# A change to a kernel

A Trainium2 kernel in Tile for eight cores. Each change is traced through the code before it is run; then its result is given, and at the end why.

## The inputs

From the reference program:

~~~python
D_MODEL = 1024
BATCH = 1
SEQ = 512
DEPTH = 1
CHUNK = 64
D_CONV = 1024
CONV_WIDTH = 3
HEAD_DIM = 64
N_HEADS = 16
D_ATT = N_HEADS * HEAD_DIM
Q_BLOCK = 128
N_GROUPS = 4
EXPERTS_PER_GROUP = 8
N_EXPERTS = N_GROUPS * EXPERTS_PER_GROUP
TOP_K = 2
D_EXPERT = 512
MOE_BLOCK = 256
EPS = 1e-6
SPLITS = (D_CONV, D_CONV, D_CONV, D_ATT, D_ATT, D_ATT, N_HEADS, D_MODEL, D_MODEL)
D_IN_PROJ = sum(SPLITS)
kernel_name = "hybrid_conv_fox_hiermoe_block"
_drawn_inputs = setup_float32
def setup_float32(seed: int = 0) -> dict:
    key = jax.random.key(0)
    ks = jax.random.split(key, 20)
    f32 = jnp.float32
    nrm = lambda k, shape, fan: jax.random.normal(k, shape, f32) * (fan ** -0.5)
    return {
        "x": jax.random.normal(ks[0], (BATCH, SEQ, D_MODEL), f32),
        "norm_mix_g": 1.0 + 0.02 * jax.random.normal(ks[1], (D_MODEL,), f32),
        "w_in": nrm(ks[2], (D_MODEL, D_IN_PROJ), D_MODEL),
        "conv_w": nrm(ks[3], (CONV_WIDTH, D_CONV), CONV_WIDTH),
        "conv_b": 0.01 * jax.random.normal(ks[4], (D_CONV,), f32),
        "b_forget": jax.random.uniform(ks[5], (N_HEADS,), f32, 1.0, 6.0),
        "w_conv_out": nrm(ks[6], (D_CONV, D_MODEL), D_CONV),
        "w_att_out": nrm(ks[7], (D_ATT, D_MODEL), D_ATT),
        "w_out": nrm(ks[8], (D_MODEL, D_MODEL), D_MODEL),
        "norm_ffn_g": 1.0 + 0.02 * jax.random.normal(ks[9], (D_MODEL,), f32),
        "w_router_group": nrm(ks[10], (D_MODEL, N_GROUPS), D_MODEL),
        "w_router_expert": nrm(ks[11], (N_GROUPS, D_MODEL, EXPERTS_PER_GROUP), D_MODEL),
        "w_e_gate": nrm(ks[12], (N_EXPERTS, D_MODEL, D_EXPERT), D_MODEL),
        "w_e_up": nrm(ks[13], (N_EXPERTS, D_MODEL, D_EXPERT), D_MODEL),
        "w_e_down": nrm(ks[14], (N_EXPERTS, D_EXPERT, D_MODEL), D_EXPERT),
        "norm_final_g": 1.0 + 0.02 * jax.random.normal(ks[15], (D_MODEL,), f32),
    }
def setup_float32(seed=0):
    import zlib
    import numpy as np
    out = dict(_drawn_inputs(seed))
    spreads = {}
    factors = {'conv_b': 4.929, 'norm_final_g': 2.864}
    for name, (base, spread) in spreads.items():
        noise = np.random.default_rng([zlib.crc32(name.encode()), seed]).standard_normal(out[name].shape)
        drawn = base * np.exp(spread * noise) if base else spread * noise
        out[name] = __import__('jax').numpy.asarray(drawn.astype(out[name].dtype))
    for name, factor in factors.items():
        out[name] = (out[name] * factor).astype(out[name].dtype)
    return out
def setup_inputs():
    return {k: jnp.asarray(v).astype(jnp.bfloat16) for k, v in setup_float32(0).items()}
~~~

## The kernel

This version passes the check below.

~~~python
import concourse.bass as bass
from concourse import mybir
from concourse.kernels.custom_comms.mesh import (
    tile_mesh_allgather_device,
    tile_mesh_alltoall_device,
)
from concourse.replica_groups import get_cc_xor_peer_info
from concourse.kernels.custom_comms.operand import DstId, remote_transfer
ALL = ("core_a", "core_b", "hbm")
G8 = [list(range(8))]
BF = mybir.dt.bfloat16
F32 = mybir.dt.float32
ALU = mybir.AluOpType
ACT = mybir.ActivationFunctionType
AX = mybir.AxisListType
S = 512
D = 1024
EPS = 1e-6
C = 64
COL = {"cb": 0, "cc": 1024, "cu": 2048, "q": 3072, "k": 4096, "v": 5120, "f": 6144, "gc": 6160, "ga": 7184}
def input_shard_spec():
    return {
        "conv_w": (None, ALL),
        "conv_b": (ALL,),
        "b_forget": (ALL,),
    }
def kernel(tc, ins, outs):
    nc = tc.nc
    V, A, P, T, Y = nc.vector, nc.scalar, nc.gpsimd, nc.tensor, nc.sync
    pid = nc.sync.partition_id()
    x = ins["x"]
    w_in = ins["w_in"]
    from contextlib import ExitStack
    ctx = ExitStack()
    cst = ctx.enter_context(tc.sbuf_pool(name="cst", bufs=1))
    ps = ctx.enter_context(tc.psum_pool(name="ps", bufs=1))
    turn = [0]
    def mm_tile(shape, dt=F32, tag=None, bufs=None):
        if tag is None:
            turn[0] = (turn[0] + 1) % 5
            tag, bufs = ("mm", 3) if turn[0] < 3 else ("pj", 2)
        return ps.tile(shape, dt, tag=tag, bufs=bufs, name=tag)
    wg = [cst.tile([128, 8, 512], BF, name=f"wg{e}") for e in range(4)]
    wu = [cst.tile([128, 8, 512], BF, name=f"wu{e}") for e in range(4)]
    w_co = cst.tile([128, 8, 512], BF, name="w_co")
    w_ao = cst.tile([128, 8, 512], BF, name="w_ao")
    w_o = cst.tile([128, 4, 1024], BF, name="w_o")
    wd = [cst.tile([128, 4, 1024], BF, name=f"wd{e}")[:] for e in range(2)]
    wd += [w[:].rearrange("p (a b) c -> p a (b c)", b=2) for w in (w_ao, w_co)]
    r1 = cst.tile([128, 8, 128], BF, name="r1")
    rg = cst.tile([128, 4, 256], BF, name="rg")
    r2 = cst.tile([128, 8, 128], BF, name="r2")
    xrcv = cst.tile([128, 512], BF, name="xrcv")
    x_own = cst.tile([128, 512], BF, name="x_own")
    g2b = cst.tile([128, 512], BF, name="g2b")
    gfb = cst.tile([128, 512], BF, name="gfb")
    wrg = cst.tile([128, 2, 4, 4], BF, name="wrg")
    wre = cst.tile([128, 4, 2, 4, 8], BF, name="wre")
    wr = cst.tile([128, 2, 4, 36], BF, name="wr")
    x1 = cst.tile([128, 512], F32, name="x1")
    h2all = cst.tile([128, 8, 512], BF, name="h2all")
    wl = cst.tile([128, 8, 4], BF, name="wl")
    zer = cst.tile([128, 512], BF, name="zer")
    bfg = cst.tile([128, 2], BF, name="bfg")
    P.dma_start(out=bfg[:], in_=ins["b_forget"][:].partition_broadcast(128))
    gv = cst.tile([1, 2, D], BF, name="gv")
    P.dma_start(out=gv[:, 0, :], in_=ins["norm_ffn_g"][:].unsqueeze(0))
    P.dma_start(out=gv[:, 1, :], in_=ins["norm_final_g"][:].unsqueeze(0))
    ident = cst.tile([128, 128], BF, name="ident")
    cmask = cst.tile([128, 128], BF, name="cmask")
    pm = cst.tile([128, 128], F32, name="pm")
    utri = cst.tile([64, 2, 64], BF, name="utri")
    ones = cst.tile([128, 128], BF, name="ones")
    iota = cst.tile([128, 64, 4], BF, name="iota")
    utriF = cst.tile([128, 128], F32, name="utriF")
    onesF = cst.tile([128, 128], F32, name="onesF")
    V.memset(zer[:], 0.0)
    def warm(n, after=None):
        with ExitStack() as es:
            if after is not None:
                es.enter_context(tc.issue_after(after.ins))
            wt = mm_tile([128, 512])
            for _ in range(n):
                T.matmul(wt[:], lhsT=zer[:, 0:128], rhs=zer[:], start=True, stop=True)
    P.memset(ident[:], 0.0)
    P.affine_select(out=ident[:], in_=ident[:], compare_op=ALU.not_equal, fill=1.0, base=0, pattern=[[-1, 128]], channel_multiplier=1)
    P.memset(cmask[:], 0.0)
    P.affine_select(out=cmask[:], in_=cmask[:], compare_op=ALU.is_ge, fill=-1e30, base=0, pattern=[[-1, 128]], channel_multiplier=1)
    V.memset(ones[:], 1.0)
    P.affine_select(out=utri[:], in_=ones[0:64, :].rearrange("p (a b) -> p a b", a=2), compare_op=ALU.is_gt, fill=0.0, base=0, pattern=[[0, 2], [1, 64]], channel_multiplier=-1)
    P.iota(iota[:], pattern=[[1, 64], [0, 4]], base=1, channel_multiplier=0, allow_small_or_imprecise_dtypes=True)
    V.memset(onesF[:], 1.0)
    P.affine_select(out=utriF[:], in_=onesF[:], compare_op=ALU.is_ge, fill=0.0, base=0, pattern=[[1, 128]], channel_multiplier=-1)
    identh = cst.tile([128, 128], BF, name="identh")
    P.tensor_scalar(out=identh[:], in0=ident[:], scalar1=0.5, scalar2=None, op0=ALU.mult)
    slot = cst.tile([128, 1], F32, name="slot")
    for h in range(2):
        P.iota(slot[h * 64 : h * 64 + 64, :], pattern=[[0, 1]], base=1, channel_multiplier=1, allow_small_or_imprecise_dtypes=True)
    epst = cst.tile([128, 1], F32, name="epst")
    V.memset(epst[:], EPS)
    for h in range(2):
        P.tensor_tensor(out=pm[:, h * 64 : h * 64 + 64], in0=ident[:, 0:64], in1=ident[:, 64:128], op=ALU.add)
    p1c = ExitStack()
    p1 = p1c.enter_context(tc.sbuf_pool(name="p1", bufs=1))
    pre = p1.tile([128, 4, 2], F32, name="pre")
    V.memset(pre[:, 0, :], 0.0)
    asm = p1.tile([128, 4, 2, 67], BF, name="asm")
    V.memset(asm[:], 0.0)
    A.preload_act_table_set("natural_log_exp_and_others")
    xs = []
    for j in range(4):
        t = p1.tile([128, D], BF, name=f"xs{j}")
        Y.dma_start(out=t[:], in_=x[0, j * 128 : (j + 1) * 128, :])
        xs.append(t)
    rows = p1.tile([12, 128], BF, name="rows")
    A.dma_start(out=rows[0:8, :], in_=ins["norm_mix_g"][:].rearrange("(k p) -> k p", p=128))
    A.dma_start(out=rows[8:11, :], in_=ins["conv_w"][:, :])
    A.dma_start(out=rows[11:12, :], in_=ins["conv_b"][:].unsqueeze(0))
    P.dma_start(out=wrg[:], in_=ins["w_router_group"][:, :].rearrange("(h p c) n -> p h c n", h=2, c=4))
    for g in range(4):
        P.dma_start(out=wre[:, g, :, :, :], in_=ins["w_router_expert"][g].rearrange("(h p c) n -> p h c n", h=2, c=4))
    P.tensor_copy(out=wr[:, :, :, 0:4], in_=wrg[:])
    for g in range(4):
        P.tensor_copy(out=wr[:, :, :, 4 + 8 * g : 12 + 8 * g], in_=wre[:, g, :, :, :])
    wv = p1.tile([128, 8, 130], BF, name="wv")
    def wslice(name, n=128):
        return w_in[:, bass.ds(pid * n + COL[name], n)].rearrange("(k p) c -> p k c", p=128)
    def small_loads():
        for h in range(2):
            hs = slice(h * 64, (h + 1) * 64)
            hc = slice(h * 512, (h + 1) * 512)
            Y.dma_start(out=x_own[hs, :], in_=x[0, bass.ds(pid * 64, 64), hc])
    Y.dma_start(out=wv[:, :, 0:128], in_=wslice("v"))
    Y.dma_start(out=wv[:, :, 128:130], in_=wslice("f", 2))
    wb = {}
    for nm in ["q", "k", "cc", "cu", "cb"]:
        wb[nm] = p1.tile([128, 8, 128], BF, name=f"w_{nm}")
        Y.dma_start(out=wb[nm][:], in_=wslice(nm))
    wgt = p1.tile([128, 8, 256], BF, name="wgt")
    Y.dma_start(out=wgt[:], in_=w_in[:, bass.ds(pid * 64 + (pid % 4) * 448 + COL["gc"], 256)].rearrange("(k p) c -> p k c", p=128))
    for i in range(2):
        wb[f"g{i}"] = wgt[:, :, i * 128 : i * 128 + 128]
    small_loads()
    half = (pid % 2) * 512
    chunks = []
    def mine(nm, e):
        return ins[nm][bass.ds(pid * 4 + e, 1), :, :].squeeze(0)
    def add_w(t, src, kt, step):
        v = src.rearrange("(k p) c -> p k c", p=128)
        for k in range(0, kt, step):
            chunks.append((t[:, k : k + step, :], v[:, k : k + step, :]))
    add_w(w_ao, ins["w_att_out"][:, bass.ds(half, 512)], 8, 2)
    add_w(w_co, ins["w_conv_out"][:, bass.ds(half, 512)], 8, 2)
    add_w(w_o, ins["w_out"][bass.ds(half, 512), :], 4, 1)
    for e in range(4):
        add_w(wg[e], mine("w_e_gate", e), 8, 2)
        add_w(wu[e], mine("w_e_up", e), 8, 2)
    for nh in range(2):
        for e in range(4):
            for h in range(2):
                cs = slice(h * 512 + nh * 256, h * 512 + nh * 256 + 256)
                chunks.append((wd[e][:, :, cs], mine("w_e_down", e)[:, cs].rearrange("(k p) c -> p k c", p=128)))
    paced = []
    def sync_dep(d, on):
        tc.add_manual_dep(
            d.ins,
            on.ins.name,
            mybir.DependencyInfo(mybir.DependencyClass.Sync, mybir.DependencyReason.DATA),
            reason="pace",
        )
    def feed(n, *gates):
        for i in range(n):
            if not chunks:
                return
            o, src = chunks.pop(0)
            d = Y.dma_start(out=o, in_=src)
            if len(paced) >= 4:
                sync_dep(d, paced[-4])
            for g in gates:
                sync_dep(d, g)
            paced.append(d)
    feed(21)
    warm(8)
    rp = mm_tile([128, 12], BF, tag="sm", bufs=1)
    lrp = T.transpose(rp[:], rows[:], ident[0:12, 0:12])
    colf = p1.tile([128, 12], F32, name="colf")
    V.tensor_copy(out=colf[:], in_=rp[:])
    cwf = colf[:, 8:12]
    warm(2, lrp)
    def spread(i, out, after):
        with tc.issue_after(after.ins):
            gp = mm_tile([128, 512])
            for h in range(2):
                T.matmul(gp[h * 64 : h * 64 + 64, :], lhsT=ones[0:1, 0:64], rhs=gv[:, i, h * 512 : h * 512 + 512], start=True, stop=True)
        A.copy(out=out[:], in_=gp[:])
    v_sb = p1.tile([128, 4, 128], BF, name="v_sb")
    f_sb = p1.tile([128, 4, 2], F32, name="f_sb")
    def vf(j):
        vp = mm_tile([128, 130])
        for k in range(8):
            T.matmul(vp[:], lhsT=xT[:, k, j * 128 : (j + 1) * 128], rhs=wv[:, k, :], start=(k == 0), stop=(k == 7))
        A.copy(out=v_sb[:, j, :], in_=vp[:, 0:128])
        V.tensor_tensor(out=f_sb[:, j, :], in0=vp[:, 128:130], in1=bfg[:], op=ALU.add)
    xT = p1.tile([128, 8, S], BF, name="xT")
    for j in range(4):
        sq = p1.tile([128, D], BF, tag="sq", bufs=2, name="sq")
        st = p1.tile([128, 3], F32, tag="st", bufs=4, name="st")
        if j == 1:
            V.scalar_tensor_tensor(out=sq[:], in0=xs[j][:], scalar=1.0, in1=xs[j][:], op0=ALU.mult, op1=ALU.mult, accum_out=st[:, 0:1])
        else:
            A.activation(out=sq[:], in_=xs[j][:], func=ACT.Square, accum_out=st[:, 0:1])
        A.activation(out=st[:, 1:2], in_=st[:, 0:1], func=ACT.Ln, scale=1.0 / D, bias=epst[:, 0:1])
        A.activation(out=st[:, 2:3], in_=st[:, 1:2], func=ACT.Exp, scale=-0.5)
        xn = p1.tile([128, D], BF, tag="xn", bufs=2, name="xn")
        V.tensor_scalar(out=xn[:], in0=xs[j][:], scalar1=st[:, 2:3], scalar2=None, op0=ALU.mult)
        tp = mm_tile([128, 8, 128], BF, tag="tp", bufs=2)
        for k in range(8):
            ltr = T.transpose(tp[:, k, :], xn[:, k * 128 : (k + 1) * 128], ident[:])
        js = slice(j * 128, (j + 1) * 128)
        V.tensor_tensor(out=xT[:, 0:5, js], in0=tp[:, 0:5, :], in1=colf[:, 0:5].unsqueeze(2).to_broadcast([128, 5, 128]), op=ALU.mult)
        for k in range(5, 8):
            A.activation(out=xT[:, k, js], in_=tp[:, k, :], func=ACT.Copy, scale=colf[:, k : k + 1])
        if j < 2:
            warm(3, ltr)
        if j >= 2:
            vf(j - 2)
    vf(2)
    vf(3)
    lastp = [None]
    def proj(nm):
        pt = mm_tile([128, 512], tag="pj", bufs=2)
        for hf in range(2):
            for k in range(8):
                lastp[0] = T.matmul(pt[:, hf * 256 : hf * 256 + 256], lhsT=wb[nm][:, k, :], rhs=xT[:, k, hf * 256 : hf * 256 + 256], start=(k == 0), stop=(k == 7))
        return pt
    qa = p1.tile([67, 2, 512], BF, name="qa")
    ka = p1.tile([67, 2, 512], BF, name="ka")
    V.memset(qa[64:67, :, :], 1.0)
    qp = proj("q")
    lq = lastp[0]
    A.copy(out=qa[0:64, 0, :], in_=qp[0:64, :])
    A.copy(out=qa[0:64, 1, :], in_=qp[64:128, :])
    lf = p1.tile([128, 4, 2], F32, name="lf")
    A.activation(out=lf[:], in_=f_sb[:], func=ACT.Abs)
    A.activation(out=lf[:], in_=lf[:], func=ACT.Exp, scale=-1.0)
    lni = A.activation(out=lf[:], in_=lf[:], func=ACT.Ln, bias=1.0)
    with tc.issue_after(lni.ins):
        A.preload_act_table_set("exp_and_others")
    V.scalar_tensor_tensor(out=lf[:], in0=f_sb[:], scalar=0.0, in1=lf[:], op0=ALU.min, op1=ALU.subtract)
    cum = mm_tile([128, 4, 2], tag="sm", bufs=1)
    V.tensor_copy(out=pre[:, 1, :], in_=lf[:, 0, :])
    V.tensor_tensor(out=pre[:, 2, :], in0=lf[:, 0, :], in1=lf[:, 1, :], op=ALU.add)
    V.tensor_tensor(out=pre[:, 3, :], in0=pre[:, 2, :], in1=lf[:, 2, :], op=ALU.add)
    with tc.issue_after(lq.ins):
        T.matmul(cum[:], lhsT=utriF[:], rhs=lf[:], start=True, stop=False)
        T.matmul(cum[:], lhsT=onesF[:], rhs=pre[:], start=False, stop=True)
    cs = p1.tile([128, 4, 2], F32, name="cs")
    V.tensor_scalar(out=cs[:], in0=cum[:], scalar1=-8.0, scalar2=None, op0=ALU.mult)
    V.tensor_copy(out=asm[:, :, :, 64], in_=cs[:])
    V.tensor_tensor(out=cs[:], in0=cs[:], in1=asm[:, :, :, 64], op=ALU.subtract)
    V.tensor_copy(out=asm[:, :, :, 65], in_=cs[:])
    V.tensor_tensor(out=asm[:, :, :, 66], in0=cs[:], in1=asm[:, :, :, 65], op=ALU.subtract)
    kp = proj("k")
    V.tensor_copy(out=ka[0:64, 0, :], in_=kp[0:64, :])
    V.tensor_copy(out=ka[0:64, 1, :], in_=kp[64:128, :])
    for h in range(2):
        ap_ = mm_tile([67, 512])
        for j in range(4):
            T.matmul(ap_[:, j * 128 : (j + 1) * 128], lhsT=asm[:, j, h, :], rhs=ident[:], start=True, stop=True)
        A.copy(out=ka[64:67, h, :], in_=ap_[64:67, :])
    v8 = lambda ap: ap.rearrange("p (s f) -> p s f", s=8)
    snd2 = p1.tile([128, 4, 2, 2, 64], BF, name="snd2")
    snd1 = p1.tile([128, 4, 2, 2, 64], BF, name="snd1")
    sndg = p1.tile([128, 4, 2, 2, 2, 64], BF, name="sndg")
    pbs = {}
    last = {}
    def scores(qb):
        n = (qb + 1) * 128
        for h in range(2):
            sp = mm_tile([128, 512], tag="mm", bufs=3)
            T.matmul(sp[:, 0:n], lhsT=qa[:, h, qb * 128 : n], rhs=ka[:, h, 0:n], start=True, stop=False)
            T.matmul(sp[:, qb * 128 : n], lhsT=ident[:], rhs=cmask[:], start=False, stop=True)
            sm = p1.tile([128, 4], F32, tag="sm", bufs=8, name="sm")
            V.reduce_max(out=sm[:, 0:1], in_=sp[:, 0:n], axis=AX.X)
            V.tensor_scalar(out=sm[:, 1:2], in0=sm[:, 0:1], scalar1=-0.125, scalar2=None, op0=ALU.mult)
            pb = p1.tile([128, 512], BF, tag="pb", bufs=8, name="pb")
            last["exp"] = A.activation(out=pb[:, 0:n], in_=sp[:, 0:n], func=ACT.Exp, scale=0.125, bias=sm[:, 1:2], accum_out=sm[:, 2:3])
            V.reciprocal(out=sm[:, 3:4], in_=sm[:, 2:3])
            V.tensor_scalar(out=pb[:, 0:n], in0=pb[:, 0:n], scalar1=sm[:, 3:4], scalar2=None, op0=ALU.mult)
            pbs[qb, h] = pb
    def weighted(qb):
        pts = []
        for h in range(2):
            tp = mm_tile([128, 4, 128], BF, tag="tp", bufs=2)
            for kb in range(qb + 1):
                T.transpose(tp[:, kb, :], pbs[qb, h][:, kb * 128 : (kb + 1) * 128], ident[:])
            pt = p1.tile([128, 4, 128], BF, tag="pt", bufs=4, name="pt")
            nc.any.tensor_copy(out=pt[:, 0 : qb + 1, :], in_=tp[:, 0 : qb + 1, :])
            pts.append(pt)
        op = mm_tile([128, 128], tag="mm", bufs=3) if qb < 2 else mm_tile([128, 128], tag="sm", bufs=1)
        for h in range(2):
            for kb in range(qb + 1):
                T.matmul(op[h * 64 : (h + 1) * 64, :], lhsT=v_sb[:, kb, h * 64 : (h + 1) * 64], rhs=pts[h][:, kb, :], start=(kb == 0), stop=(kb == qb))
        opv = op[:].rearrange("p (s f) -> p s f", s=2)
        last["own"] = A.copy(out=snd2[:, qb, 0, :, :], in_=opv)
        if qb == 0:
            last["own"] = last["att"] = A.copy(out=snd2[:, qb, 1, :, :], in_=opv[:, ::-1, :])
        else:
            V.tensor_copy(out=snd2[:, qb, 1, :, :], in_=opv[:, ::-1, :])
    cc_sb = p1.tile([128, 512], BF, name="cc_sb")
    z = p1.tile([128, 514], F32, name="z")
    acc = p1.tile([128, 512], F32, name="acc")
    V.memset(z[:, 0:2], 0.0)
    slots = lambda t: t[:].rearrange("p g b t f -> p (g b) (t f)")
    def conv_in():
        ccp = proj("cc")
        A.copy(out=cc_sb[:], in_=ccp[:])
        scores(2)
        cup = proj("cu")
        V.tensor_tensor(out=z[:, 2:514], in0=cc_sb[:], in1=cup[:], op=ALU.mult)
        A.activation(out=acc[:], in_=z[:, 2:514], func=ACT.Identity, scale=cwf[:, 2:3], bias=cwf[:, 3:4])
        V.scalar_tensor_tensor(out=acc[:], in0=z[:, 1:513], scalar=cwf[:, 1:2], in1=acc[:], op0=ALU.mult, op1=ALU.add)
        V.scalar_tensor_tensor(out=acc[:], in0=z[:, 0:512], scalar=cwf[:, 0:1], in1=acc[:], op0=ALU.mult, op1=ALU.add)
    def gate_proj(i):
        gp = proj(f"g{i}")[:].rearrange("p (g t f) -> p g t f", g=4, t=2)
        last["tanh"] = A.activation(out=sndg[:, :, 0, :, i, :], in_=gp, func=ACT.Tanh, scale=0.5)
        eng = P if i == 0 else V
        last["swap"] = eng.tensor_copy(out=sndg[:, :, 1, :, i, :], in_=sndg[:, :, 0, ::-1, i, :])
    scores(3)
    conv_in()
    weighted(3)
    cbp = proj("cb")
    v4 = lambda ap: ap.rearrange("p (g t f) -> p g t f", g=4, t=2)
    V.tensor_tensor(out=snd1[:, :, 0, :, :], in0=v4(acc[:]), in1=v4(cbp[:]), op=ALU.mult)
    for t in range(2):
        V.tensor_copy(out=snd1[:, :, 1, t, :], in_=snd1[:, :, 0, 1 - t, :])
    tile_mesh_alltoall_device(tc, r1[:], slots(snd1), replica_groups=G8, stream="c1")
    scores(1)
    gate_proj(0)
    scores(0)
    weighted(2)
    gate_proj(1)
    with tc.collective(replica_groups=G8, shared_outs=[rg[:]], sems=1, stream="cg") as cc:
        for arm in tc.SwitchCoreId([mybir.EngineType.Pool]):
            rank = arm.logical % 8
            sends, free = [], 0xFFFF
            peers = [(bit, get_cc_xor_peer_info(arm.logical, bit, node_id_4=arm.node_id_4)) for bit in (0, 2, 4, 6)]
            for bit, peer in sorted(peers, key=lambda p: bin(p[1].peer_dma_mask).count("1")):
                engines = [i for i in range(16) if free & peer.peer_dma_mask & (1 << i)][:4]
                mask = sum(1 << i for i in engines)
                free &= ~mask
                assert len(engines) == 4
                sends.append(
                    remote_transfer(
                        dst_ids=[DstId(rid=peer.peer_routing_id, pnc=peer.peer_pid)],
                        dma_engine_mask=mask,
                        remote_sem=cc.sems[0].sem,
                        src=sndg[:, (rank ^ bit) >> 1, rank & 1, :, :, :].rearrange("p b t f -> p (b t f)"),
                        dst=rg[:, rank >> 1, :],
                    )
                )
            cc.remote_dma_fused(sends)
        cc.wait_inc(cc.sems[0], 16, acquire=[rg[:]])
    weighted(1)
    weighted(0)
    tile_mesh_alltoall_device(tc, r2[:], slots(snd2), replica_groups=G8, stream="c2")
    lti, lex = last["tanh"], last["exp"]
    feed(8, lti, last["att"])
    with tc.issue_after(lti.ins), tc.issue_after(lex.ins), tc.issue_after(last["own"].ins):
        A.preload_act_table_set("natural_log_exp_and_others")
    p1c.close()
    p2c = ExitStack()
    p2 = p2c.enter_context(tc.sbuf_pool(name="p2", bufs=1, reuse_waits="tile"))
    mT = p2.tile([128, 4, 128], BF, name="mT")
    t1 = p2.tile([128, 4, 128], F32, name="t1")
    t2 = p2.tile([128, 4, 128], F32, name="t2")
    gate = lambda b, t: rg[:].rearrange("p (j b) (t c f) -> p j b t c f", b=2, t=2, c=2)[:, :, b, t, :, :]
    quad = lambda tl, t: tl[:, :, t * 64 : t * 64 + 64].rearrange("p (j c) f -> p j c f", c=2)
    yc = mm_tile([128, 4, 128])
    for cb in range(4):
        for k in range(8):
            T.matmul(yc[:, cb, :], lhsT=w_co[:, k, cb * 128 : (cb + 1) * 128], rhs=r1[:, k, :], start=(k == 0), stop=(k == 7))
    ya = mm_tile([128, 4, 128])
    for cb in range(4):
        for k in range(8):
            lya = T.matmul(ya[:, cb, :], lhsT=w_ao[:, k, cb * 128 : (cb + 1) * 128], rhs=r2[:, k, :], start=(k == 0), stop=(k == 7))
    for t in (1, 0):
        V.scalar_tensor_tensor(out=quad(t1, t), in0=gate(0, t), scalar=1.0, in1=quad(yc, t), op0=ALU.add, op1=ALU.mult)
    for t in (1, 0):
        ts = slice(t * 64, t * 64 + 64)
        V.scalar_tensor_tensor(out=quad(t2, t), in0=gate(1, t), scalar=1.0, in1=quad(ya, t), op0=ALU.add, op1=ALU.mult)
        V.tensor_tensor(out=mT[:, :, ts], in0=t1[:, :, ts], in1=t2[:, :, ts], op=ALU.add)
    lop = [None]
    def out_part(t, last):
        xps = []
        for a in range(2):
            xp = mm_tile([128, 256])
            for k in range(4):
                for h in range(2):
                    c0 = h * 512 + a * 256
                    lop[0] = T.matmul(xp[h * 64 : (h + 1) * 64, :], lhsT=mT[:, k, t * 64 : t * 64 + 64], rhs=w_o[:, k, c0 : c0 + 256], start=(k == 0), stop=last and (k == 3))
            xps.append(xp)
        return xps
    warm(4, lya)
    xpp = out_part(1, True)
    xsnd = p2.tile([128, 512], BF, name="xsnd")
    A.copy(out=xsnd[:, 0:256], in_=xpp[0][:])
    lxs = V.tensor_copy(out=xsnd[:, 256:512], in_=xpp[1][:])
    feed(5, lxs)
    with tc.collective(replica_groups=G8, shared_outs=[xrcv[:]], sems=1, stream="pair") as cc:
        for arm in tc.SwitchCoreId([mybir.EngineType.Pool]):
            peer = get_cc_xor_peer_info(arm.logical, 1, node_id_4=arm.node_id_4)
            cc.remote_dma(
                xrcv[:],
                xsnd[:],
                remote_sem=cc.sems[0],
                dma_engine_mask=peer.peer_dma_mask,
                pid=peer.peer_pid,
                routing_id=peer.peer_routing_id,
            )
        cc.wait_inc(cc.sems[0], 16, acquire=[xrcv[:]])
    xp = out_part(0, False)
    spread(0, g2b, lop[0])
    spread(1, gfb, lop[0])
    x1g = p2.tile([128, 512], F32, name="x1g")
    for i in range(2):
        T.matmul(xp[i][:], lhsT=ident[:], rhs=xrcv[:, i * 256 : i * 256 + 256], start=False, stop=True)
    for i in range(2):
        cs = slice(i * 256, i * 256 + 256)
        V.scalar_tensor_tensor(out=x1[:, cs], in0=xp[i][:], scalar=0.5, in1=x_own[:, cs], op0=ALU.mult, op1=ALU.add)
    def norm_rstd(src, nm, n, after=None):
        sq = p2.tile([128, n, 512 // n], BF, name=f"sq_{nm}")
        st = p2.tile([128, 4], F32, name=f"st_{nm}")
        pp = mm_tile([128, 1], tag="sm", bufs=1)
        for i in range(n):
            if i == 0:
                A.activation(out=sq[:, i, :], in_=src[:, i, :], func=ACT.Square, accum_out=st[:, i : i + 1])
            else:
                V.scalar_tensor_tensor(out=sq[:, i, :], in0=src[:, i, :], scalar=1.0, in1=src[:, i, :], op0=ALU.mult, op1=ALU.mult, accum_out=st[:, i : i + 1])
            with ExitStack() as es:
                if after is not None:
                    es.enter_context(tc.issue_after(after.ins))
                T.matmul(pp[:], lhsT=pm[:], rhs=st[:, i : i + 1], start=(i == 0), stop=(i == n - 1))
        A.activation(out=st[:, 2:3], in_=pp[:], func=ACT.Ln, scale=1.0 / D, bias=epst[:, 0:1])
        A.activation(out=st[:, 3:4], in_=st[:, 2:3], func=ACT.Exp, scale=-0.5)
        return st[:, 3:4]
    h2 = p2.tile([128, 512], BF, name="h2")
    rs = norm_rstd(x1[:].rearrange("p (a b) -> p a b", a=2), "ffn", 2)
    for i in range(2):
        cs = slice(i * 256, i * 256 + 256)
        V.tensor_tensor(out=x1g[:, cs], in0=x1[:, cs], in1=g2b[:, cs], op=ALU.mult)
    lh2 = A.activation(out=h2[:, 256:512], in_=x1g[:, 256:512], func=ACT.Copy, scale=rs)
    V.tensor_scalar(out=h2[:, 0:256], in0=x1g[:, 0:256], scalar1=rs, scalar2=None, op0=ALU.mult)
    tile_mesh_allgather_device(tc, h2all[:], h2[:], "R p f -> S p R f", replica_groups=G8, stream="c3")
    feed(2, lh2)
    h2T = p2.tile([128, 4, 2, 2, 64], BF, name="h2T")
    for ci in range(2):
        tp = mm_tile([128, 2, 128], BF, tag="tp", bufs=2)
        for c2 in range(2):
            lht = T.transpose(tp[:, c2, :], h2[:].rearrange("p (f c) -> p c f", c=4)[:, 2 * ci + c2, :], ident[:])
        dst = h2T[:, 2 * ci : 2 * ci + 2, :, :, :].rearrange("p c h v i -> p (c h) v i")
        src = tp[:].rearrange("p c (h i) -> p (c h) i", h=2).unsqueeze(2).to_broadcast([128, 4, 2, 64])
        if ci == 0:
            A.copy(out=dst, in_=src)
        else:
            V.tensor_copy(out=dst, in_=src)
    warm(2, lht)
    lg = mm_tile([128, 36], tag="sm", bufs=1)
    for k in range(8):
        h, c = k // 4, k % 4
        llg = T.matmul(lg[:], lhsT=h2T[:, c, h, :, :].rearrange("p a b -> p (a b)"), rhs=wr[:, h, c, :], start=(k == 0), stop=(k == 7))
    warm(8, llg)
    rt = p2.tile([128, 16], F32, name="rt")
    lem = p2.tile([128, 4, 8], F32, name="lem")
    ex = p2.tile([128, 32], F32, name="ex")
    pen = p2.tile([128, 4], F32, name="pen")
    eg = p2.tile([128, 4], F32, name="eg")
    lems = lem[:].rearrange("p a b -> p (a b)")
    V.reduce_max(out=rt[:, 0:1], in_=lg[:, 0:4], axis=AX.X)
    V.tensor_scalar(out=pen[:], in0=lg[:, 0:4], scalar1=rt[:, 0:1], scalar2=-1e30, op0=ALU.is_lt, op1=ALU.mult)
    V.tensor_scalar(out=eg[:], in0=lg[:, 0:4], scalar1=rt[:, 0:1], scalar2=None, op0=ALU.subtract)
    A.activation(out=eg[:], in_=eg[:], func=ACT.Exp, accum_out=rt[:, 1:2])
    V.tensor_tensor(out=lem[:], in0=lg[:, 4:36].rearrange("p (a b) -> p a b", a=4), in1=pen[:].unsqueeze(2).to_broadcast([128, 4, 8]), op=ALU.add)
    V.max(out=rt[:, 8:16], in_=lems)
    V.tensor_scalar(out=ex[:], in0=lems, scalar1=rt[:, 8:9], scalar2=None, op0=ALU.subtract)
    lri = A.activation(out=ex[:], in_=ex[:], func=ACT.Exp)
    with tc.issue_after(lri.ins):
        A.preload_act_table_set("exp_and_others")
    wz = p2.tile([128, 32], F32, name="wz")
    V.scalar_tensor_tensor(out=wz[:], in0=lems, scalar=rt[:, 9:10], in1=ex[:], op0=ALU.is_ge, op1=ALU.mult, accum_out=rt[:, 2:3])
    V.tensor_tensor(out=rt[:, 3:4], in0=rt[:, 1:2], in1=rt[:, 2:3], op=ALU.mult)
    V.reciprocal(out=rt[:, 4:5], in_=rt[:, 3:4])
    wsnd = p2.tile([128, 8, 4], BF, name="wsnd")
    lws = V.tensor_scalar(out=wsnd[:].rearrange("p a b -> p (a b)"), in0=wz[:], scalar1=rt[:, 4:5], scalar2=None, op0=ALU.mult)
    tile_mesh_alltoall_device(tc, wl[:], wsnd[:], replica_groups=G8, stream="c4")
    wall = p2.tile([128, 8, 32], BF, name="wall")
    tile_mesh_allgather_device(tc, wall[:], wsnd[:].rearrange("p a b -> p (a b)"), "R p f -> S p R f", replica_groups=G8, stream="c5")
    feed(len(chunks), lws)
    msk = p2.tile([128, 9, 4], BF, name="msk")
    V.memset(msk[:, 8, :], 0.0)
    V.tensor_scalar(out=msk[:, 0:8, :], in0=wl[:], scalar1=0.0, scalar2=None, op0=ALU.is_gt)
    pos = mm_tile([128, 9, 4], tag="sm", bufs=1)
    T.matmul(pos[:], lhsT=utri[:].rearrange("p a b -> p (a b)"), rhs=msk[0:64, :, :], start=True, stop=False)
    for r in range(8):
        lpos = T.matmul(pos[:, r + 1 :, :], lhsT=ones[0:64, :], rhs=msk[0:64, r : r + 1, :].to_broadcast([64, 8 - r, 4]), start=False, stop=(r == 7))
    def tok_rows(src, rhs, nm):
        by2 = p2.tile([128, 4, 4], BF, name=nm)
        for h in range(2):
            hs = slice(h * 64, h * 64 + 64)
            V.tensor_copy(out=by2[hs, :, :], in_=src[hs, :, :].rearrange("p (q h) e -> p q h e", h=2)[:, :, h, :])
        res = []
        for pr in range(2):
            o = mm_tile([128, 512], tag="tp", bufs=2)
            for q in range(4):
                for ep in range(2):
                    e = 2 * pr + ep
                    T.matmul(
                        o[ep * 64 : ep * 64 + 64, q * 128 : (q + 1) * 128],
                        lhsT=by2[:, q, e : e + 1].to_broadcast([128, 64]),
                        rhs=rhs[:],
                        start=True,
                        stop=True,
                    )
            res.append(o)
        return res
    wT = p2.tile([128, 2, 512], BF, name="wT")
    for pr, o in enumerate(tok_rows(wl, identh, "wl2")):
        A.copy(out=wT[:, pr, :], in_=o[:])
    p1t = p2.tile([128, 8, 4], BF, name="p1t")
    V.scalar_tensor_tensor(out=p1t[:], in0=pos[:, 0:8, :], scalar=1.0, in1=msk[:, 0:8, :], op0=ALU.add, op1=ALU.mult)
    sel = p2.tile([128, 8, C, 4], BF, name="sel")
    for q in range(2):
        rr = slice(4 * q, 4 * q + 4)
        V.tensor_tensor(
            out=sel[:, rr, :, :],
            in0=iota[:].unsqueeze(1).to_broadcast([128, 4, C, 4]),
            in1=p1t[:, rr, :].unsqueeze(2).to_broadcast([128, 4, C, 4]),
            op=ALU.is_equal,
        )
    selm = sel[:].rearrange("p r j e -> p r (j e)")
    def open_bank(bank, after):
        with tc.issue_after(after.ins):
            T.matmul(bank, lhsT=zer[:, 0:128], rhs=zer[:], start=True, stop=False)
    xg = p2.tile([128, 8, 256], BF, name="xg")
    for cp in range(2):
        gps = [mm_tile([128, 2, 256]) for _ in range(2)]
        if cp == 0:
            for gp in gps:
                open_bank(gp[:].rearrange("p a b -> p (a b)"), llg)
        order = [(r, c2) for c2 in range(2) for r in range(8)]
        if cp == 0:
            order.sort(key=lambda rc: rc[0] // 4)
        for i, (r, c2) in enumerate(order):
            c = cp * 2 + c2
            for h in range(2):
                hs = slice(h * 64, h * 64 + 64)
                lgt = T.matmul(
                    gps[h][:, c2, :],
                    lhsT=h2all[hs, r, c * 128 : (c + 1) * 128],
                    rhs=selm[hs, r, :],
                    start=(cp == 1 and r == 0),
                    stop=(i == 15 if cp == 0 else r == 7),
                )
        for h in range(2):
            nc.any.tensor_copy(
                out=xg[:, h * 4 + cp * 2 : h * 4 + cp * 2 + 2, :].rearrange("p k (e j) -> p k e j", e=4),
                in_=gps[h][:].rearrange("p k (j e) -> p k e j", e=4),
            )
    def sel_rows():
        pT = tok_rows(p1t, ident, "p1t2")
        selT = p2.tile([128, 2, 512], BF, name="selT")
        for pr in range(2):
            V.scalar_tensor_tensor(out=selT[:, pr, :], in0=pT[pr][:], scalar=slot[:, 0:1], in1=wT[:, pr, :], op0=ALU.is_equal, op1=ALU.mult)
        mall = p2.tile([128, 8, 32], BF, name="mall")
        V.tensor_scalar(out=mall[:], in0=wall[:], scalar1=0.0, scalar2=None, op0=ALU.is_gt)
        cnt = mm_tile([128, 32], tag="sm", bufs=1)
        for r in range(8):
            T.matmul(cnt[:], lhsT=ones[0:64, :], rhs=mall[0:64, r, :], start=(r == 0), stop=(r == 7))
        top = p2.tile([1, 1], mybir.dt.int32, name="top")
        V.reduce_max(out=top[:], in_=cnt[0:1, :], axis=AX.X)
        return selT, top, mall
    hts = []
    for e in range(4):
        au = mm_tile([128, 2, 4, C])
        steps = [(gi, ft, k) for gi in range(2) for ft in range(4) for k in range(8)]
        if e == 0:
            open_bank(au[:].rearrange("p a b c -> p (a b c)"), lgt)
            steps.sort(key=lambda t: t[2] % 4 // 2)
        for i, (gi, ft, k) in enumerate(steps):
            w = (wg[e], wu[e])[gi]
            T.matmul(
                au[:, gi, ft, :],
                lhsT=w[:, k, ft * 128 : (ft + 1) * 128],
                rhs=xg[:, k, e * C : (e + 1) * C],
                start=(e > 0 and k == 0),
                stop=(k == 7 if e > 0 else i == 63),
            )
        th = p2.tile([128, 4, C], F32, tag="th", bufs=2, name="th")
        lth = A.activation(out=th[:], in_=au[:, 0, :, :], func=ACT.Tanh, scale=0.5)
        V.scalar_tensor_tensor(out=th[:], in0=th[:], scalar=1.0, in1=au[:, 0, :, :], op0=ALU.add, op1=ALU.mult)
        ht = p2.tile([128, 4, C], BF, tag="ht", bufs=4, name="ht")
        V.tensor_tensor(out=ht[:], in0=th[:], in1=au[:, 1, :, :], op=ALU.mult)
        hts.append(ht)
        if e == 1:
            selT, top, mall = sel_rows()
    with tc.issue_after(lth.ins):
        A.preload_act_table_set("natural_log_exp_and_others")
    ye = p2.tile([128, 2, 2, 512], BF, name="ye")
    ysnd = p2.tile([128, 2, 8, 256], BF, tag="big2", name="ysnd")
    yrcv = p2.tile([128, 2, 8, 256], BF, tag="big1", name="yrcv")
    def down(nh, pr):
        yp = mm_tile([128, 2, 256])
        for ft in range(4):
            for ep in range(2):
                T.matmul(
                    yp[ep * 64 : (ep + 1) * 64, :, :],
                    lhsT=hts[pr * 2 + ep][:, ft, :],
                    rhs=wd[pr * 2 + ep][:, ft, :].rearrange("p (h n c) -> p h n c", h=2, n=2)[:, :, nh, :],
                    start=(ft == 0),
                    stop=(ft == 3),
                )
        if pr == 0:
            A.copy(out=ye[:, nh, pr, :], in_=yp[:].rearrange("p a b -> p (a b)"))
        else:
            V.tensor_copy(out=ye[:, nh, pr, :], in_=yp[:].rearrange("p a b -> p (a b)"))
    def scatter(nh, s2s):
        for s2 in s2s:
            yp = mm_tile([128, 2, 256])
            for si in range(2):
                s = 2 * s2 + si
                for pr in range(2):
                    for h in range(2):
                        T.matmul(yp[h * 64 : (h + 1) * 64, si, :], lhsT=selT[:, pr, s * 64 : (s + 1) * 64], rhs=ye[:, nh, pr, h * 256 : (h + 1) * 256], start=(pr == 0), stop=(pr == 1))
            if s2 % 2 == 0:
                A.copy(out=ysnd[:, nh, 2 * s2 : 2 * s2 + 2, :], in_=yp[:])
            else:
                V.tensor_copy(out=ysnd[:, nh, 2 * s2 : 2 * s2 + 2, :], in_=yp[:])
    def exchange(nh):
        tile_mesh_alltoall_device(tc, yrcv[:, nh, :, :], ysnd[:, nh, :, :], replica_groups=G8, stream=f"y{nh}")
    down(0, 0)
    down(0, 1)
    down(1, 0)
    scatter(0, (0, 1))
    down(1, 1)
    scatter(0, (2, 3))
    exchange(0)
    scatter(1, range(4))
    exchange(1)
    most = nc.values_load(top[:], min_val=0, max_val=S)
    with tc.If(most > C):
        pall = mm_tile([128, 8, 32], tag="mm", bufs=3)
        T.matmul(pall[:], lhsT=utri[:].rearrange("p a b -> p (a b)"), rhs=mall[0:64, :, :], start=True, stop=False)
        for r in range(7):
            T.matmul(pall[:, r + 1 :, :], lhsT=ones[0:64, :], rhs=mall[0:64, r : r + 1, :].to_broadcast([64, 7 - r, 32]), start=False, stop=(r == 6))
        over = p2.tile([128, 8, 32], BF, name="over")
        V.scalar_tensor_tensor(out=over[:], in0=pall[:], scalar=C - 0.5, in1=wall[:], op0=ALU.is_gt, op1=ALU.mult)
        myw = p2.tile([128, 32], BF, name="myw")
        Y.dma_start(out=myw[:], in_=over[:, bass.ds(pid, 1), :].squeeze(1))
        with tc.For_i(0, 32, 1) as e:
            one = lambda nm: ins[nm][bass.ds(e, 1), :, :].squeeze(0)
            Y.dma_start(out=wg[0][:].rearrange("p (h c) n -> p h c n", h=2), in_=one("w_e_gate").rearrange("(h p c) n -> p h c n", h=2, c=4))
            Y.dma_start(out=wu[0][:].rearrange("p (h c) n -> p h c n", h=2), in_=one("w_e_up").rearrange("(h p c) n -> p h c n", h=2, c=4))
            Y.dma_start(out=wd[0], in_=one("w_e_down").rearrange("(k p) c -> p k c", p=128))
            we = p2.tile([128, 1], F32, name="we")
            V.tensor_copy(out=we[:], in_=myw[:, bass.ds(e, 1)])
            gu = []
            for w in (wg[0], wu[0]):
                pt = mm_tile([128, 512], tag="mm", bufs=3)
                for k in range(8):
                    T.matmul(pt[:], lhsT=h2T[:, k % 4, k // 4, :, :].rearrange("p a b -> p (a b)"), rhs=w[:, k, :], start=(k == 0), stop=(k == 7))
                gu.append(pt)
            sg = p2.tile([128, 512], F32, name="sg")
            V.tensor_scalar(out=sg[:], in0=gu[0][:], scalar1=-80.0, scalar2=None, op0=ALU.max)
            A.activation(out=sg[:], in_=sg[:], func=ACT.Exp, scale=-1.0)
            V.tensor_scalar(out=sg[:], in0=sg[:], scalar1=1.0, scalar2=None, op0=ALU.add)
            V.reciprocal(out=sg[:], in_=sg[:])
            V.tensor_tensor(out=sg[:], in0=sg[:], in1=gu[0][:], op=ALU.mult)
            hb = p2.tile([128, 512], BF, name="hb")
            V.tensor_tensor(out=hb[:], in0=sg[:], in1=gu[1][:], op=ALU.mult)
            tp = mm_tile([128, 4, 64], BF, tag="tp", bufs=2)
            for ft in range(4):
                T.transpose(tp[:, ft, :], hb[0:64, ft * 128 : (ft + 1) * 128], ident[0:64, 0:64])
            hbT = p2.tile([128, 4, 64], BF, name="hbT")
            V.tensor_copy(out=hbT[:], in_=tp[:])
            dn = mm_tile([128, 512], tag="pj", bufs=2)
            for ft in range(4):
                for h in range(2):
                    T.matmul(dn[h * 64 : (h + 1) * 64, :], lhsT=hbT[:, ft, :], rhs=wd[0][:, ft, h * 512 : (h + 1) * 512], start=(ft == 0), stop=(ft == 3))
            V.scalar_tensor_tensor(out=x1[:], in0=dn[:], scalar=we[:, 0:1], in1=x1[:], op0=ALU.mult, op1=ALU.add)
    fp = mm_tile([128, 2, 256])
    xf = p2.tile([128, 2, 256], F32, name="xf")
    xfg = p2.tile([128, 2, 256], F32, name="xfg")
    x1v = x1[:].rearrange("p (a b) -> p a b", a=2)
    for nh in range(2):
        for r in range(8):
            lsum = T.matmul(fp[:, nh, :], lhsT=ident[:], rhs=yrcv[:, nh, r, :], start=(r == 0), stop=(r == 7))
        V.tensor_tensor(out=xf[:, nh, :], in0=fp[:, nh, :], in1=x1v[:, nh, :], op=ALU.add)
        V.tensor_tensor(out=xfg[:, nh, :], in0=xf[:, nh, :], in1=gfb[:, nh * 256 : nh * 256 + 256], op=ALU.mult)
        if nh == 0:
            warm(2, lsum)
    rs = norm_rstd(xf[:], "fin", 2, lsum)
    o_sb = p2.tile([128, 2, 256], BF, name="o_sb")
    fin = p2.tile([128, 2, 8, 256], BF, tag="big2", name="fin")
    for nh in range(2):
        if nh == 0:
            V.tensor_scalar(out=o_sb[:, nh, :], in0=xfg[:, nh, :], scalar1=rs, scalar2=None, op0=ALU.mult)
        else:
            A.activation(out=o_sb[:, nh, :], in_=xfg[:, nh, :], func=ACT.Copy, scale=rs)
        tile_mesh_allgather_device(tc, fin[:, nh, :, :], o_sb[:, nh, :], "R p f -> S p R f", replica_groups=G8, stream=f"f{nh}")
    for nh in range(2):
        for h in range(2):
            eng = Y if h == 0 else A
            c0 = h * 512 + nh * 256
            eng.dma_start(
                out=outs[0][0, :, c0 : c0 + 256].rearrange("(r i) f -> i r f", i=64),
                in_=fin[h * 64 : (h + 1) * 64, nh, :, :],
            )
    p2c.close()
    ctx.close()
~~~

## The check

Each version is built for the chip and then run in the instruction-level simulator with its race detector on. The run must end, and the outputs must be finite and agree with the reference within bounds. A version can fail by a data race, a semaphore race, a deadlock, NaN or inf, wrong values, a read of memory that it has not written, or a refusal by the build. The simulator fills memory that was never written with NaN and refuses most reads of bytes that still belong to an earlier tile. Tile gives a tile its slot at its first write; tiles of one tag take their slots in the order in which the code first writes them, while other ready work may be reordered; a deadlock over slots is found when the kernel is built.

## Change 1, to the kernel above

~~~diff
--- before.py
+++ after.py
@@ -428,7 +428,7 @@
     for i in range(2):
         cs = slice(i * 256, i * 256 + 256)
         V.scalar_tensor_tensor(out=x1[:, cs], in0=xp[i][:], scalar=0.5, in1=x_own[:, cs], op0=ALU.mult, op1=ALU.add)
-    def norm_rstd(src, nm, n, after=None):
+    def norm_rstd(src, nm, n, after=None, scaled=None):
         sq = p2.tile([128, n, 512 // n], BF, name=f"sq_{nm}")
         st = p2.tile([128, 4], F32, name=f"st_{nm}")
         pp = mm_tile([128, 1], tag="sm", bufs=1)
@@ -436,19 +436,20 @@
             if i == 0:
                 A.activation(out=sq[:, i, :], in_=src[:, i, :], func=ACT.Square, accum_out=st[:, i : i + 1])
             else:
-                V.scalar_tensor_tensor(out=sq[:, i, :], in0=src[:, i, :], scalar=1.0, in1=src[:, i, :], op0=ALU.mult, op1=ALU.mult, accum_out=st[:, i : i + 1])
+                lsq = V.scalar_tensor_tensor(out=sq[:, i, :], in0=src[:, i, :], scalar=1.0, in1=src[:, i, :], op0=ALU.mult, op1=ALU.mult, accum_out=st[:, i : i + 1])
             with ExitStack() as es:
                 if after is not None:
                     es.enter_context(tc.issue_after(after.ins))
                 T.matmul(pp[:], lhsT=pm[:], rhs=st[:, i : i + 1], start=(i == 0), stop=(i == n - 1))
+        if scaled is not None:
+            for i in range(n):
+                with tc.issue_after(lsq.ins):
+                    V.tensor_tensor(out=scaled[0][:, i, :], in0=src[:, i, :], in1=scaled[1][:, i * 256 : i * 256 + 256], op=ALU.mult)
         A.activation(out=st[:, 2:3], in_=pp[:], func=ACT.Ln, scale=1.0 / D, bias=epst[:, 0:1])
         A.activation(out=st[:, 3:4], in_=st[:, 2:3], func=ACT.Exp, scale=-0.5)
         return st[:, 3:4]
     h2 = p2.tile([128, 512], BF, name="h2")
-    rs = norm_rstd(x1[:].rearrange("p (a b) -> p a b", a=2), "ffn", 2)
-    for i in range(2):
-        cs = slice(i * 256, i * 256 + 256)
-        V.tensor_tensor(out=x1g[:, cs], in0=x1[:, cs], in1=g2b[:, cs], op=ALU.mult)
+    rs = norm_rstd(x1[:].rearrange("p (a b) -> p a b", a=2), "ffn", 2, None, (x1g[:].rearrange("p (a b) -> p a b", a=2), g2b))
     lh2 = A.activation(out=h2[:, 256:512], in_=x1g[:, 256:512], func=ACT.Copy, scale=rs)
     V.tensor_scalar(out=h2[:, 0:256], in0=x1g[:, 0:256], scalar1=rs, scalar2=None, op0=ALU.mult)
     tile_mesh_allgather_device(tc, h2all[:], h2[:], "R p f -> S p R f", replica_groups=G8, stream="c3")
@@ -687,33 +688,40 @@
                 for h in range(2):
                     T.matmul(dn[h * 64 : (h + 1) * 64, :], lhsT=hbT[:, ft, :], rhs=wd[0][:, ft, h * 512 : (h + 1) * 512], start=(ft == 0), stop=(ft == 3))
             V.scalar_tensor_tensor(out=x1[:], in0=dn[:], scalar=we[:, 0:1], in1=x1[:], op0=ALU.mult, op1=ALU.add)
-    fp = mm_tile([128, 2, 256])
+    fps = [mm_tile([128, 256]) for _ in range(2)]
     xf = p2.tile([128, 2, 256], F32, name="xf")
     xfg = p2.tile([128, 2, 256], F32, name="xfg")
     x1v = x1[:].rearrange("p (a b) -> p a b", a=2)
     for nh in range(2):
         for r in range(8):
-            lsum = T.matmul(fp[:, nh, :], lhsT=ident[:], rhs=yrcv[:, nh, r, :], start=(r == 0), stop=(r == 7))
-        V.tensor_tensor(out=xf[:, nh, :], in0=fp[:, nh, :], in1=x1v[:, nh, :], op=ALU.add)
-        V.tensor_tensor(out=xfg[:, nh, :], in0=xf[:, nh, :], in1=gfb[:, nh * 256 : nh * 256 + 256], op=ALU.mult)
+            lsum = T.matmul(fps[nh][:], lhsT=ident[:], rhs=yrcv[:, nh, r, :], start=(r == 0), stop=(r == 7))
+        V.tensor_tensor(out=xf[:, nh, :], in0=fps[nh][:], in1=x1v[:, nh, :], op=ALU.add)
         if nh == 0:
             warm(2, lsum)
-    rs = norm_rstd(xf[:], "fin", 2, lsum)
+    rs = norm_rstd(xf[:], "fin", 2, lsum, (xfg, gfb))
     o_sb = p2.tile([128, 2, 256], BF, name="o_sb")
-    fin = p2.tile([128, 2, 8, 256], BF, tag="big2", name="fin")
-    for nh in range(2):
-        if nh == 0:
-            V.tensor_scalar(out=o_sb[:, nh, :], in0=xfg[:, nh, :], scalar1=rs, scalar2=None, op0=ALU.mult)
-        else:
-            A.activation(out=o_sb[:, nh, :], in_=xfg[:, nh, :], func=ACT.Copy, scale=rs)
-        tile_mesh_allgather_device(tc, fin[:, nh, :, :], o_sb[:, nh, :], "R p f -> S p R f", replica_groups=G8, stream=f"f{nh}")
-    for nh in range(2):
-        for h in range(2):
-            eng = Y if h == 0 else A
-            c0 = h * 512 + nh * 256
-            eng.dma_start(
-                out=outs[0][0, :, c0 : c0 + 256].rearrange("(r i) f -> i r f", i=64),
-                in_=fin[h * 64 : (h + 1) * 64, nh, :, :],
+    fin = p2.tile([128, 8, 2, 256], BF, tag="big2", name="fin")
+    V.tensor_scalar(out=o_sb[:, 0, :], in0=xfg[:, 0, :], scalar1=rs, scalar2=None, op0=ALU.mult)
+    A.activation(out=o_sb[:, 1, :], in_=xfg[:, 1, :], func=ACT.Copy, scale=rs)
+    with tc.collective(replica_groups=G8, shared_outs=[fin[:]], sems=1, stream="fin") as cc:
+        for arm in tc.SwitchCoreId([mybir.EngineType.Pool]):
+            rank = arm.logical % 8
+            peer = get_cc_xor_peer_info(arm.logical, rank, node_id_4=arm.node_id_4)
+            cc.remote_dma(
+                fin[:, rank, :, :].rearrange("p a b -> p (a b)"),
+                o_sb[:].rearrange("p a b -> p (a b)"),
+                remote_sem=cc.sems[0],
+                dma_engine_mask=peer.peer_dma_mask,
+                pid=peer.peer_pid,
+                routing_id=peer.peer_routing_id,
             )
+            if rank == 0:
+                cc.wait_inc(cc.sems[0], 4 * 16 + 4 * 8, acquire=[fin[:]])
+    for h in range(2):
+        eng = Y if h == 0 else A
+        eng.dma_start(
+            out=outs[0][0, :, h * 512 : h * 512 + 512].rearrange("(r i) f -> i r f", i=64),
+            in_=fin[h * 64 : (h + 1) * 64, :, :, :].rearrange("p r a b -> p r (a b)"),
+        )
     p2c.close()
     ctx.close()
~~~

### Trace

1. Hunks in the diff's order.
- `norm_rstd` gains `scaled`, binds `lsq`, and does the gain multiplies inside itself.
- The "ffn" call passes `x1g` and `g2b`, and the old multiply loop is removed.
- `fp` (one PSUM bank holding two halves) becomes `fps`, two `mm_tile`s. The `xfg` multiplies move into `norm_rstd`.
- `fin` is reshaped from [128, 2, 8, 256] to [128, 8, 2, 256], still tag "big2".
- The two allgathers "f0" and "f1" become one hand-written collective "fin" with one semaphore and a wait in one arm only.
- The output DMAs fall from four to two.

2. Does the "ffn" multiply still write the right bytes? `scaled[0][:, i, :]` is a [128, 256] slice of the rearranged `x1g`, `src[:, i, :]` is `x1` columns 0–255 then 256–511, and `scaled[1][:, i * 256 : i * 256 + 256]` is the matching slice of `g2b`. With n = 2, `lsq` is bound at i = 1 before its use. The products equal those of the removed lines, and `h2` reads `x1g` after the call.

3. Can `issue_after(lsq.ins)` form a cycle? `lsq` and the two multiplies are all on the Vector engine. `lsq` reads only `src` and writes `sq` and `st`, so it needs nothing from the multiplies. The edge points forward. All operands are SBUF, and fp32 times bf16 into fp32 is an ordinary elementwise form.

4. "fin" call: `xfg` is passed as a tile of [128, 2, 256], so `xfg[:, i, :]` works. Its inputs `xf` are written in both trips of the `nh` loop before the call, and `gfb` by `spread(1, gfb, lop[0])`. `o_sb` then reads `xfg` after both writes.

5. PSUM for `fps`: can the slots block? Each `mm_tile` takes the next of five turns, three for "mm" and two for "pj". First writes come in the order `fps[0]`, the `warm` tile, `fps[1]`. The `warm` tile has no reader and is issued after `lsum` of nh = 0. No tile waits for a later tile of its tag.
Each [128, 256] fp32 tile is 1 KiB and is padded to a bank. Each group opens with `start=(r == 0)`, and the Trainium skill's PSUM page says that `first_mm` clears only that bank's bits. With separate banks, the second group cannot touch the first. The add reads one PSUM input and one SBUF input, which is legal.

6. Shape and order of `fin`: 8 * 2 * 256 bf16 is 8192 bytes per partition, the same as `ysnd`, so "big2" does not grow. The send puts `o_sb` (512 contiguous elements) into `fin[:, rank, :, :]`. On output, partition h*64+i, rank r, column a*256+b goes to token r*64+i, column h*512+a*256+b. That matches the old `c0 = h * 512 + nh * 256`.

7. Who receives? `get_cc_xor_peer_info(arm.logical, rank, ...)` with `rank = arm.logical % 8`.
- Core 0: peer 0 xor 0 = 0.
- Core 3: peer 3 xor 3 = 0.
- Core 7: peer 7 xor 7 = 0.

Every core sends once, and always to core 0. The old allgather filled `fin` on all eight. So core 0 gets ranks 0 to 7, and cores 1 to 7 receive nothing in `fin`.

8. Count on core 0: `4 * 16 + 4 * 8` = 96. In "cg", four sends of 4 engines each meet a wait of 16, so a send adds one per engine in its mask. In "pair", one send with its peer's full mask meets 16. Eight sends with full masks then give 96 if four masks have 16 engines and four have 8. The sort in "cg" by `bin(...).count("1")` shows that mask sizes differ. The mask helper's body is left out; the constant is consistent with the printed code but not proved by it. On cores 1 to 7 the semaphore gets no increment and nobody waits there, so no hang follows.

9. What happens after the collective on core 3? `if rank == 0:` encloses `cc.wait_inc(..., acquire=[fin[:]])`, so core 3 acquires nothing. The two `eng.dma_start` lines stand outside every arm and have no rank test. Core 3 therefore issues both reads of `fin[h * 64 : (h + 1) * 64, :, :, :]`.
Is any of it written there? The only line with `fin` as destination is the `remote_dma`, and step 7 shows that it lands on core 0. Not even core 3's own rank is stored locally, since its peer is 0.

10. What do those bytes hold on core 3? `fin` shares tag "big2" with `ysnd`, and the pool has bufs=1, so `fin` takes the slot where `ysnd` lay. `ysnd` was written by `scatter` and read by the "y0" and "y1" exchanges. The bytes belong to the earlier tile `ysnd`, with no write of `fin` over them. The simulator refuses such a read. If it were allowed, core 3's `outs[0]` would hold expert partial sums in place of the result.

11. Could the check look at core 0 alone? How outputs of the eight cores are collected is not printed. Even then the read on cores 1 to 7 is executed, and the refusal of earlier-tile bytes concerns the read, not the output compare. It would pass only if declaring `shared_outs=[fin[:]]` counted as giving `fin` its bytes on every core; the collective's body is left out.

12. Races on core 0: eight sends write disjoint `fin[:, rank]` slices, and the wait for the full count precedes the output DMAs. The DMA page says that only the full count means that all data landed; a total over all senders has no smaller passing value. Whether a sender waits until core 0 has released `ysnd` lies in the collective's unseen ready signals. This is no finding.

13. Weighing: the norm, PSUM and layout changes hold, and the constant 96 is plausible. The firm fault is the unguarded read of `fin` on seven cores that never receive it, met on every schedule. The forecast is a refused read of bytes still owned by `ysnd`; wrong values on those cores come second. What keeps a pass possible is a collector that takes only core 0, together with a collective that marks `fin` as written everywhere.

Verdict before the run: it reads memory that it has not written, or goes out of bounds (chance of passing: 36 in 100).

### Result

The version read memory that it had not written, or went out of bounds.

~~~text
concourse.bass_interp.WorkerFailure: Worker process crashed during simulation: 2 (exit code 1), 3 (exit code 1), 4 (exit code 1), 5 (exit code 1), 6 (exit code 1), 7 (exit code 1)
Worker 2 raised RuntimeError: Attempt to read data for sbuf tensor fin_2723 (id: 159) accessed memory that's potentially conflicting with
- ysnd_2462 (line 610, id: 146)
(The other workers' errors are in this exception's `raised`, and on stderr.)
~~~

## Trying a fix

Steps 7, 9 and 10 found this fault: worker 2's `fin_2723` read meets `ysnd_2462` bytes in "big2", because sends reach only core 0. Every core executes the output DMAs, so a repair must fill `fin` everywhere; guarding them would leave seven cores' `outs[0]` unwritten.

~~~diff
--- before.py
+++ after.py
@@ -704,18 +704,5 @@
     V.tensor_scalar(out=o_sb[:, 0, :], in0=xfg[:, 0, :], scalar1=rs, scalar2=None, op0=ALU.mult)
     A.activation(out=o_sb[:, 1, :], in_=xfg[:, 1, :], func=ACT.Copy, scale=rs)
-    with tc.collective(replica_groups=G8, shared_outs=[fin[:]], sems=1, stream="fin") as cc:
-        for arm in tc.SwitchCoreId([mybir.EngineType.Pool]):
-            rank = arm.logical % 8
-            peer = get_cc_xor_peer_info(arm.logical, rank, node_id_4=arm.node_id_4)
-            cc.remote_dma(
-                fin[:, rank, :, :].rearrange("p a b -> p (a b)"),
-                o_sb[:].rearrange("p a b -> p (a b)"),
-                remote_sem=cc.sems[0],
-                dma_engine_mask=peer.peer_dma_mask,
-                pid=peer.peer_pid,
-                routing_id=peer.peer_routing_id,
-            )
-            if rank == 0:
-                cc.wait_inc(cc.sems[0], 4 * 16 + 4 * 8, acquire=[fin[:]])
+    tile_mesh_allgather_device(tc, fin[:].rearrange("p r a b -> p r (a b)"), o_sb[:].rearrange("p a b -> p (a b)"), "R p f -> S p R f", replica_groups=G8, stream="fin")
     for h in range(2):
         eng = Y if h == 0 else A
~~~

The one gather writes all eight rank slices of `fin` on every core and declares its own wait, so both output DMAs read landed bytes. Its shapes, [128, 8, 512] from [128, 512], equal those of stream "c3", and `fin` keeps its 8192 bytes. The merged exchange, the layout and the two stores stay. What remains is a second fault in the moved multiplies or in `fps` that the crash hid; the trace found both sound. Chance of passing: 91 in 100.

The patched version passed the check.

The pass confirms that an exchange which fills `fin` on every core removes the refused read; it was not run on a chip. The patch cures the fault but gives up the single receiver and the hand-written sends. "must fill `fin` everywhere" is too strong: a rank test on the reads also removes them, and how outputs are collected is not printed. That the gather "declares its own wait" is a guess at a left-out body.

## Why change 1 failed

The rule that decides is that the simulator refuses most reads of bytes still belonging to an earlier tile, the output DMAs' reads of `fin` among them; it comes from the stated check and the message. Before the change, the gathers "f0" and "f1" filled `fin` on every core, so the DMAs needed no rank test.

On a chip (not run) cores 1 to 7 would store old `ysnd` bytes to their `outs[0]`. Whether that spoils the result depends on whether those copies are used, which is not printed.

The trace in hindsight. The forecast was right; steps 7, 9 and 10 decided it. One reason in step 8 is false, though its conclusion that nothing hangs holds: a read of `fin` after the arms join waits for the largest count that any arm announced, and the join raises the semaphore to that count on the cores whose arm announced less. So the DMAs on cores 1 to 7 do wait, which step 9 misses with "acquires nothing", but that wait brings no data into `fin`.

Step 11 guessed that `shared_outs` might mark `fin` as written everywhere; the message refutes that. Its other doubt, a check of core 0 alone, stays open and does not excuse the read. Worker 8 is not in the list of crashed workers though the same code applies to it; why is not shown.

Step 8 left the mask sizes to an unseen helper, and step 12 left the release of `ysnd` on core 0 to unseen signals. The patched version drops those sends, so its pass settles neither the 96 nor that release.

To carry over. When an allgather is replaced by sends to one core, compute the peer for every rank, and check that every core which later reads the destination either receives those bytes or has them written there in some other way; where it does not, the read needs a rank test.
